# Placement of the within-chunk part of the RWKV output product in the step schedule

A Trainium2 kernel in raw Bass, reviewed for correctness before it was run.

## The reference

~~~python
import math
import jax, jax.numpy as jnp
from jax import lax
import numpy as np
D_MODEL = 1024
BATCH = 1
SEQ = 512
DEPTH = 2
N_GROUPS = 4
GROUP_WIDTH = D_MODEL // N_GROUPS
D_MIX = N_GROUPS * GROUP_WIDTH
HEAD_DIM = 64
N_HEADS_G = GROUP_WIDTH // HEAD_DIM
RWKV_LORA = 32
RWKV_DECAY_SCALE = math.exp(-0.5)
RWKV_LNX_EPS = 64e-5
RWKV_IN = 3 * GROUP_WIDTH + 2 * RWKV_LORA
RWKV_COLS = RWKV_IN + GROUP_WIDTH
BRANCH_COLS = 4 * GROUP_WIDTH
W_IN_COLS = RWKV_COLS + 3 * BRANCH_COLS
CONV_WIDTH = 3
MOBA_BLOCK = 256
MOBA_TOPK = 3
MOBA_QBLOCK = 128
RET_CHUNK = 128
REL_BUCKETS = 32
REL_MAX_DIST = 128
NORM_EPS = 1e-6
kernel_name = "hymba_style_rwkv7_conv_moba_retnet_hybrid"
def rmsnorm(x, w):
    xf = x.astype(jnp.float32)
    y = xf * lax.rsqrt(jnp.mean(xf * xf, axis=-1, keepdims=True) + NORM_EPS)
    return (y * w.astype(jnp.float32)).astype(x.dtype)
def token_shift(u):
    return jnp.pad(u, ((0, 0), (1, 0), (0, 0)))[:, :-1]
def rwkv7_time_mix(p, mu, w0, w2, a0, a2, k_k, k_a, r_k, lnx_w, lnx_b):
    B, T, _ = p.shape
    H, N, G, L = N_HEADS_G, HEAD_DIM, GROUP_WIDTH, RWKV_LORA
    p = p + (token_shift(p) - p) * mu
    r, k, v, wl, al = jnp.split(p, [G, 2 * G, 3 * G, 3 * G + L], axis=-1)
    decay = jnp.exp(-RWKV_DECAY_SCALE * jax.nn.sigmoid(w0 + jnp.tanh(wl) @ w2))
    a = jax.nn.sigmoid(a0 + al @ a2)
    kk = (k * k_k).reshape(B, T, H, N).astype(jnp.float32)
    kk = kk / jnp.maximum(jnp.sqrt(jnp.sum(kk * kk, axis=-1, keepdims=True)), 1e-12)
    k = k * (1.0 + (a - 1.0) * k_a)
    def heads(t):
        return t.reshape(B, T, H, N).astype(jnp.float32)
    rh, kh, vh = heads(r), heads(k), heads(v)
    to_time = lambda t: t.transpose(1, 0, 2, 3)
    xs = (to_time(rh), to_time(heads(decay)), to_time(kh), to_time(vh),
          to_time(kk), to_time(heads(a)))
    def step(state, inp):
        r_t, w_t, k_t, v_t, kk_t, a_t = inp
        s_kk = jnp.einsum('bhij,bhj->bhi', state, kk_t)
        state = (state * w_t[:, :, None, :]
                 - s_kk[..., None] * (kk_t * a_t)[:, :, None, :]
                 + v_t[..., None] * k_t[:, :, None, :])
        y_t = jnp.einsum('bhij,bhj->bhi', state, r_t)
        return state, y_t
    state0 = jnp.zeros((B, H, N, N), jnp.float32)
    _, y = lax.scan(step, state0, xs)
    y = y.transpose(1, 0, 2, 3)
    mean = jnp.mean(y, axis=-1, keepdims=True)
    var = jnp.mean(jnp.square(y - mean), axis=-1, keepdims=True)
    y = ((y - mean) * lax.rsqrt(var + RWKV_LNX_EPS)).reshape(B, T, G)
    y = y * lnx_w.astype(jnp.float32) + lnx_b.astype(jnp.float32)
    bonus = jnp.sum(rh * kh * r_k.astype(jnp.float32), axis=-1, keepdims=True) * vh
    y = y + bonus.reshape(B, T, G)
    return y.astype(p.dtype)
def short_conv_mix(p, conv_w):
    T = p.shape[1]
    b_gate, c_gate, h = jnp.split(p, 3, axis=-1)
    u = c_gate * h
    up = jnp.pad(u, ((0, 0), (CONV_WIDTH - 1, 0), (0, 0)))
    y = up[:, 0:T] * conv_w[0]
    for j in range(1, CONV_WIDTH):
        y = y + up[:, j:j + T] * conv_w[j]
    return b_gate * y
def t5_bucket(dist):
    max_exact = REL_BUCKETS // 2
    d_f = jnp.maximum(dist, 1).astype(jnp.float32)
    large = max_exact + (jnp.log(d_f / max_exact) / math.log(REL_MAX_DIST / max_exact)
                         * (REL_BUCKETS - max_exact)).astype(jnp.int32)
    large = jnp.minimum(large, REL_BUCKETS - 1)
    return jnp.where(dist < max_exact, dist, large)
def moba_attention(q, k, v, rel_bias):
    B, T, _ = q.shape
    H, Dh, BLK, QB = N_HEADS_G, HEAD_DIM, MOBA_BLOCK, MOBA_QBLOCK
    to_heads = lambda t: t.reshape(B, T, H, Dh).transpose(0, 2, 1, 3)
    q, k, v = to_heads(q) * (Dh ** -0.5), to_heads(k), to_heads(v)
    nb = -(-T // BLK)
    pad = nb * BLK - T
    kp = jnp.pad(k, ((0, 0), (0, 0), (0, pad), (0, 0))).reshape(B, H, nb, BLK, Dh)
    vp = jnp.pad(v, ((0, 0), (0, 0), (0, pad), (0, 0))).reshape(B, H, nb, BLK, Dh)
    k_mean = jnp.mean(kp, axis=3)
    gate = jnp.einsum('bhtd,bhnd->bhtn', q, k_mean).astype(jnp.float32)
    q_block = jnp.arange(T) // BLK
    fully_past = jnp.arange(nb)[None, :] < q_block[:, None]
    gate = jnp.where(fully_past, gate, -jnp.inf)
    ksel = min(MOBA_TOPK, nb)
    top_val, top_idx = lax.top_k(gate, ksel)
    sel_ok = jnp.isfinite(top_val)
    nqb = T // QB
    def to_items(t):
        X = t.shape[-1]
        return t.reshape(B, H, nqb, QB, X).transpose(0, 2, 1, 3, 4).reshape(B * nqb, H, QB, X)
    items = jnp.arange(B * nqb)
    bias_tab = rel_bias.T
    offs = jnp.arange(BLK)
    def one_item(args):
        item, q_i, idx_i, ok_i = args
        b = item // nqb
        qb = item % nqb
        kb = lax.dynamic_index_in_dim(kp, b, 0, keepdims=False)
        vb = lax.dynamic_index_in_dim(vp, b, 0, keepdims=False)
        k_sel = jax.vmap(lambda kh, ih: kh[ih])(kb, idx_i)
        v_sel = jax.vmap(lambda vh, ih: vh[ih])(vb, idx_i)
        ib = (qb * QB) // BLK
        k_own = lax.dynamic_index_in_dim(kb, ib, 1, keepdims=False)
        v_own = lax.dynamic_index_in_dim(vb, ib, 1, keepdims=False)
        q_pos = qb * QB + jnp.arange(QB)
        sel_pos = idx_i[..., None] * BLK + offs
        own_pos = ib * BLK + offs
        bias_sel = jax.vmap(lambda tab, bk: tab[bk])(bias_tab, t5_bucket(q_pos[None, :, None, None] - sel_pos))
        own_dist = q_pos[:, None] - own_pos[None, :]
        bias_own = bias_tab[:, t5_bucket(jnp.maximum(own_dist, 0))]
        s_sel = jnp.einsum('hqd,hqnkd->hqnk', q_i, k_sel) + bias_sel
        s_sel = jnp.where(ok_i[..., None], s_sel, -jnp.inf)
        s_own = jnp.einsum('hqd,hkd->hqk', q_i, k_own) + bias_own
        s_own = jnp.where((own_dist >= 0)[None], s_own, -jnp.inf)
        logits = jnp.concatenate([s_sel.reshape(H, QB, ksel * BLK), s_own], axis=-1).astype(jnp.float32)
        prob = jax.nn.softmax(logits, axis=-1).astype(v.dtype)
        p_sel = prob[..., :ksel * BLK].reshape(H, QB, ksel, BLK)
        p_own = prob[..., ksel * BLK:]
        return (jnp.einsum('hqnk,hqnkd->hqd', p_sel, v_sel)
                + jnp.einsum('hqk,hkd->hqd', p_own, v_own))
    out = lax.map(one_item, (items, to_items(q), to_items(top_idx), to_items(sel_ok)))
    out = out.reshape(B, nqb, H, QB, Dh).transpose(0, 1, 3, 2, 4).reshape(B, T, H * Dh)
    return out
def rotate_every_two(x, pos):
    half = x.shape[-1] // 2
    theta = 1.0 / (10000.0 ** jnp.linspace(0.0, 1.0, half))
    ang = pos[:, None] * theta[None, :]
    sin, cos = jnp.sin(ang).astype(x.dtype), jnp.cos(ang).astype(x.dtype)
    x1, x2 = x[..., 0::2], x[..., 1::2]
    return jnp.stack([x1 * cos - x2 * sin, x1 * sin + x2 * cos], axis=-1).reshape(x.shape)
def retention_chunkwise(q, k, v):
    B, T, _ = q.shape
    H, Dh, C = N_HEADS_G, HEAD_DIM, RET_CHUNK
    to_heads = lambda t: t.reshape(B, T, H, Dh).transpose(0, 2, 1, 3).astype(jnp.float32)
    pos = jnp.arange(T, dtype=jnp.float32)
    q = rotate_every_two(to_heads(q), pos)
    k = rotate_every_two(to_heads(k), pos) * (Dh ** -0.5)
    v = to_heads(v)
    log_gamma = jnp.log(1.0 - 2.0 ** (-5.0 - jnp.arange(H, dtype=jnp.float32)))
    idx = jnp.arange(C, dtype=jnp.float32)
    diff = idx[:, None] - idx[None, :]
    decay_intra = jnp.where(diff >= 0, jnp.exp(log_gamma[:, None, None] * jnp.maximum(diff, 0.0)), 0.0)
    q_decay = jnp.exp(log_gamma[:, None] * (idx + 1.0))[..., None]
    k_decay = jnp.exp(log_gamma[:, None] * (C - 1.0 - idx))[..., None]
    chunk_decay = jnp.exp(log_gamma * C)[:, None, None]
    nc = T // C
    chunks = lambda t: t.reshape(B, H, nc, C, Dh).transpose(2, 0, 1, 3, 4)
    def step(R, inp):
        qc, kc, vc = inp
        inner = jnp.einsum('bhnd,bhmd->bhnm', qc, kc) * decay_intra
        y = (jnp.einsum('bhnm,bhmd->bhnd', inner, vc)
             + jnp.einsum('bhnd,bhde->bhne', qc * q_decay, R))
        R = R * chunk_decay + jnp.einsum('bhmd,bhme->bhde', kc * k_decay, vc)
        return R, y
    R0 = jnp.zeros((B, H, Dh, Dh), jnp.float32)
    _, y = lax.scan(step, R0, (chunks(q), chunks(k), chunks(v)))
    y = y.transpose(1, 0, 3, 2, 4).reshape(B, T, H, Dh)
    y = y * lax.rsqrt(jnp.mean(y * y, axis=-1, keepdims=True) + NORM_EPS)
    return y.reshape(B, T, H * Dh)
def hybrid_layer(x, norm_w, w_in, w_out, rwkv_mu, rwkv_w0, rwkv_w2, rwkv_a0, rwkv_a2,
                 rwkv_k_k, rwkv_k_a, rwkv_r_k, rwkv_lnx_w, rwkv_lnx_b, conv_w, rel_bias):
    G = GROUP_WIDTH
    h = rmsnorm(x, norm_w)
    proj = h @ w_in
    p_rwkv, p_conv, p_moba, p_ret = jnp.split(
        proj, [RWKV_COLS, RWKV_COLS + BRANCH_COLS, RWKV_COLS + 2 * BRANCH_COLS], axis=-1)
    dt = proj.dtype
    y_rwkv = rwkv7_time_mix(p_rwkv[..., :RWKV_IN], rwkv_mu, rwkv_w0, rwkv_w2, rwkv_a0, rwkv_a2,
                            rwkv_k_k, rwkv_k_a, rwkv_r_k, rwkv_lnx_w, rwkv_lnx_b)
    y_rwkv = y_rwkv.astype(dt) * jax.nn.silu(p_rwkv[..., RWKV_IN:])
    y_conv = short_conv_mix(p_conv[..., :3 * G], conv_w).astype(dt) * jax.nn.silu(p_conv[..., 3 * G:])
    y_moba = moba_attention(p_moba[..., :G], p_moba[..., G:2 * G], p_moba[..., 2 * G:3 * G], rel_bias)
    y_moba = y_moba.astype(dt) * jax.nn.silu(p_moba[..., 3 * G:])
    y_ret = retention_chunkwise(p_ret[..., :G], p_ret[..., G:2 * G], p_ret[..., 2 * G:3 * G])
    y_ret = y_ret.astype(dt) * jax.nn.silu(p_ret[..., 3 * G:])
    y = jnp.concatenate([y_rwkv, y_conv, y_moba, y_ret], axis=-1)
    return x + y @ w_out
def setup_inputs(seed: int = 0) -> dict:
    key = jax.random.key(seed)
    ks = jax.random.split(key, 17)
    f32 = jnp.float32
    nrm = lambda k, shape: jax.random.normal(k, shape, f32)
    G, L = GROUP_WIDTH, RWKV_LORA
    return {
        "x": nrm(ks[0], (BATCH, SEQ, D_MODEL)),
        "norm_w": 1.0 + 0.02 * nrm(ks[1], (DEPTH, D_MODEL)),
        "w_in": nrm(ks[2], (DEPTH, D_MODEL, W_IN_COLS)) * D_MODEL ** -0.5,
        "w_out": nrm(ks[3], (DEPTH, D_MIX, D_MODEL)) * D_MIX ** -0.5,
        "rwkv_mu": jax.random.uniform(ks[4], (DEPTH, RWKV_IN), f32),
        "rwkv_w0": 0.5 * nrm(ks[5], (DEPTH, G)),
        "rwkv_w2": nrm(ks[6], (DEPTH, L, G)) * 0.5 * L ** -0.5,
        "rwkv_a0": 0.5 * nrm(ks[7], (DEPTH, G)),
        "rwkv_a2": nrm(ks[8], (DEPTH, L, G)) * 0.5 * L ** -0.5,
        "rwkv_k_k": 0.85 + 0.05 * nrm(ks[9], (DEPTH, G)),
        "rwkv_k_a": 1.0 + 0.05 * nrm(ks[10], (DEPTH, G)),
        "rwkv_r_k": 0.1 * nrm(ks[11], (DEPTH, N_HEADS_G, HEAD_DIM)),
        "rwkv_lnx_w": 1.0 + 0.02 * nrm(ks[12], (DEPTH, G)),
        "rwkv_lnx_b": 0.02 * nrm(ks[13], (DEPTH, G)),
        "conv_w": nrm(ks[14], (DEPTH, CONV_WIDTH, G)) * CONV_WIDTH ** -0.5,
        "rel_bias": 0.5 * nrm(ks[15], (REL_BUCKETS, N_HEADS_G)),
        "final_norm_w": 1.0 + 0.02 * nrm(ks[16], (D_MODEL,)),
    }
def reference(x, norm_w, w_in, w_out, rwkv_mu, rwkv_w0, rwkv_w2, rwkv_a0, rwkv_a2,
              rwkv_k_k, rwkv_k_a, rwkv_r_k, rwkv_lnx_w, rwkv_lnx_b, conv_w, rel_bias,
              final_norm_w):
    for l in range(DEPTH):
        x = hybrid_layer(x, norm_w[l], w_in[l], w_out[l], rwkv_mu[l], rwkv_w0[l], rwkv_w2[l],
                         rwkv_a0[l], rwkv_a2[l], rwkv_k_k[l], rwkv_k_a[l], rwkv_r_k[l],
                         rwkv_lnx_w[l], rwkv_lnx_b[l], conv_w[l], rel_bias)
    return rmsnorm(x, final_norm_w)
_drawn_inputs = setup_inputs
def setup_inputs(seed=0):
    import zlib
    import numpy as np
    out = dict(_drawn_inputs(seed))
    spreads = {}
    factors = {'rwkv_k_k': 8.0,
     'rwkv_lnx_w': 6.953,
     'rwkv_lnx_b': 6.882,
     'final_norm_w': 8.165,
     'rel_bias': 3.522}
    for name, (base, spread) in spreads.items():
        noise = np.random.default_rng([zlib.crc32(name.encode()), seed]).standard_normal(out[name].shape)
        drawn = base * np.exp(spread * noise) if base else spread * noise
        out[name] = __import__('jax').numpy.asarray(drawn.astype(out[name].dtype))
    for name, factor in factors.items():
        out[name] = (out[name] * factor).astype(out[name].dtype)
    return out
~~~

## The kernel before

This version passed the check below.

Parts that the change does not touch are left out, as marked.

~~~python
import math
from contextlib import ExitStack
import numpy as np
import concourse.bass as bass
from concourse import mybir
F32 = mybir.dt.float32
F32R = mybir.dt.float32r
I32 = mybir.dt.int32
U8 = mybir.dt.uint8
ALU = mybir.AluOpType
ACT = mybir.ActivationFunctionType
AX_X = mybir.AxisListType.X
P = 128
DEPTH = 2
T = 512
D = 1024
G = 256
HEADS = 4
N = 64
NT = T // P
KT = D // P
CH = 64
NCH = T // CH
MATS = NT * HEADS
LORA = 32
BUCKETS = 32
DECAY = math.exp(-0.5)
NORM_EPS = 1e-6
LNX_EPS = 64e-5
MASKED = -1e30
BLK = 16
RAW, HI, LO = 2, 4, 4
DIST = T + P
PITCH = CH * CH + CH
RWKV, CONV, MOBA, RET = 0, 1088, 2112, 3136
TILE_COLS = {"wa": 768, "rwkv_g0": 832, "rwkv_g1": 960}
for _base, _names in ((RWKV, ("r", "k", "v")), (CONV, ("cb", "cc", "ch", "conv_g")),
                      (MOBA, ("mq", "mk", "mv", "moba_g")), (RET, ("rq", "rk", "rv", "ret_g"))):
    for _i, _n in enumerate(_names):
        for _p in range(2):
            TILE_COLS[f"{_n}{_p}"] = _base + G * _i + P * _p
TILES = ["k0", "k1", "wa", "r0", "r1", "v0", "v1", "rwkv_g0", "rwkv_g1",
         "rq0", "rq1", "rk0", "rk1", "rv0", "rv1", "mv0", "mv1", "ret_g0", "ret_g1",
         "mq0", "mk0", "mq1", "mk1", "moba_g0", "moba_g1",
         "cc0", "cc1", "ch0", "ch1", "cb0", "cb1", "conv_g0", "conv_g1"]
LAST_TILE = TILES[-1]
WIDE = ("rv0", "rv1", "mv0", "mv1")
OUT_SLOTS = [f"out{q}" for q in range(8)]
OUT_EARLY = (0, 1, 2, 4, 5, 6)
STREAM = TILES + OUT_SLOTS
POOL_HIGH = ("mq1", "mk1", "moba_g0", "moba_g1")
HIGH_BEHIND = {"ret_g0": "mq0", "ret_g1": "mk0"}
def high_on_pool(i):
    return i < HI or STREAM[i % len(STREAM)] in POOL_HIGH
def highs_before(i, on_pool):
    return sum(high_on_pool(j) == on_pool for j in range(i))
MU, W0, A0, KKP, KAP, RKP, LNW, LNB, CONVW = 0, 7, 9, 11, 13, 15, 17, 19, 21
N_ROWS = 27
MU_ROW = {"r0": 0, "r1": 1, "k0": 2, "k1": 3, "v0": 4, "v1": 5, "wa": 6}
MUC, HW0, HA0, KA2, KA1 = 0, 7, 9, 11, 13
N_DER = 15
CONSTS = [("ident", 128), ("head_mean", 128), ("causal", 128),
          ("score_mask", 256), ("eye64", 64), ("k_decay", 16),
          ("chunk_reset", 512), ("cos", 512), ("sin", 512)]
COL, _at = {}, 0
for _n, _w in CONSTS:
    COL[_n] = (_at, _at + _w)
    _at += _w
N_CONST = _at
PARTS = ((0, 1), (2,), (3,))
UNITS = 2 * len(PARTS)
def chunk_place(c):
    return c ^ 1 if c // 2 % 2 else c
def slot(t, h):
    return (t % 2 * (NT // 2) + t // 2) * HEADS + h
IMAGE = [(j, odd, c) for j in range(2 * HEADS) for odd in range(2) for c in range(2)]
def unit_blocks(u):
    out, at = [], 0
    for qb in PARTS[u % len(PARTS)]:
        out.append((qb, at, (qb + 1) * P))
        at += (qb + 1) * P
    return out
def unit_first(u):
    return sum(2 * len(PARTS[v % len(PARTS)]) for v in range(u))
def layer_steps():
    s = [("k_pair",)]
    s += [("shift", "k0"), ("shift", "k1"), ("kk_input",), ("shift", "wa"), ("shift", "r0"), ("kk_square",),
          ("kk_norm",), ("kk_unit", 0), ("lora_tanh",), ("shift", "r1"), ("kk_unit", 1), ("lora",), ("shift", "v0"), ("decay_scan",), ("shift", "v1"),
          ("decay_exp",), ("factors", 0), ("gate", "rwkv", 0), ("factors", 1), ("gate", "rwkv", 1), ("factors", 2)]
    s += [("copy", "rq0"), ("copy", "rq1"), ("bonus",), ("rotate", "rq0"),
          ("copy", "rk0"), ("rotate", "rq1"), ("scores", 0), ("scores", 1), ("copy", "rk1"), ("rotate", "rk0"), ("to_rows", "v"), ("scores", 2),
          ("scores", 3), ("wide", 0, 0), ("wide", 0, 1), ("rotate", "rk1"), ("wide", 0, 2), ("wide", 0, 3),
          ("to_rows", "kap"), ("to_rows", "bet"), ("block_rows", 0), ("wide", 1, 0), ("wide", 1, 1), ("wide_out", 0), ("wide_out", 1),
          ("to_rows", "alp"), ("block_rows", 1), ("wide", 1, 2), ("wide", 1, 3), ("wide_out", 2), ("wide_out", 3), ("to_rows", "rk"),
          ("block_rows", 2)]
    last = [("gate", "ret", 0), ("gate", "ret", 1)] + [("copy", j) for j in ("mq0", "mk0", "mq1", "mk1")] + [("gate", "moba", 0), ("gate", "moba", 1)]
    last += [("conv_c", 0), ("conv_c", 1), ("conv_h", 0), ("conv_h", 1), ("conv_b", 0), ("conv_b", 1), ("gate", "conv", 0), ("gate", "conv", 1)]
    slots = 2 * len(last)
    mid, after = [[] for _ in range(slots)], [[] for _ in range(slots)]
    after[0] += [("retain_state",), ("retain_scores", 0), ("retain_scores", 1)]
    after[1] += [("centre_v",), ("inverse_eye",)]
    after[2] += [("retain_values",), ("retain_out", 0), ("retain_out", 1)]
    after[5] += [("ret_low",)]
    for i, step in [(INV0, ("inverse_x",)), (INV0, ("chunk_b",)),
                    (INV0 + 1, ("inverse_y",)), (INV0 + 1, ("inverse_yt",)),
                    (INV0 + 3, ("corner_x",)), (INV0 + 4, ("corner_t",)), (9, ("ret_stat",)), (10, ("chunk_uw",)),
                    (11, ("chunk_gh",)), (17, ("chunk_y1",)), (21, ("ln_square",)), (22, ("ln_var",))]:
        mid[i].append(step)
    for c in range(1, NCH - 1):
        if c % 2:
            mid[12 + c].insert(0, ("chain", c))
    after[9] += [("ret_root",), ("ret_recip", 0)]
    for u in range(UNITS + 1):
        if u > 0:
            mid[11 + 2 * u].append(("attend_turn", u - 1))
            after[11 + 2 * u].append(("attend_values", u - 1))
            if u % 3 == 0:
                after[11 + 2 * u].append(("attend_out", u // 3 - 1))
        if u in (1, 2, 3):
            after[11 + 2 * u].append(("chain", 2 * u))
        if u < UNITS:
            (after[11 + 2 * u] if u else mid[10]).append(("attend_scores", u))
            (mid[12 + 2 * u] if u else after[11]).append(("attend_norm", u))
    mid[15].insert(1, ("chunk_q",))
    mid[16].append(("queries",))
    after[19].append(("chunk_y",))
    for i, step in [(10, ("ret_recip", 1)), (11, ("ret_recip", 2)), (12, ("ret_recip", 3)), (13, ("ret_finish", 0)), (14, ("ret_finish", 1)),
                    (21, ("conv_taps", 0)), (24, ("conv_taps", 1)), (22, ("ln_recip", 0)), (23, ("ln_recip", 1)), (25, ("ln_recip", 2)), (26, ("ln_recip", 3)),
                    (26, ("ln_scale", 0)), (27, ("ln_scale", 1)), (28, ("rwkv_finish", 0))]:
        after[i].append(step)
    for i in range(slots):
        step, job = last[i // 2], project_name(last[i // 2])
        s += [("quarter", job, 2 * (i % 2))] + mid[i] + [("quarter", job, 2 * (i % 2) + 1)]
        if i < slots - 1:
            s += [step] * (i % 2) + after[i]
    s += [("split_y", k) for k in Y_ORDER[:4]] + [("rwkv_finish", 1), ("split_y", 0), last[-1], ("conv_out", 0), ("split_y", 1), ("conv_out", 1)]
    s += [("split_y", k) for k in Y_ORDER[6:]] + [("out", q) for q in range(5)] + [("out_end",)]
    return s
INV0 = 4
def project_name(step):
    kind = step[0]
    if kind == "gate":
        return f"{step[1]}_g{step[2]}"
    if kind in ("conv_c", "conv_h", "conv_b"):
        return {"conv_c": "cc", "conv_h": "ch", "conv_b": "cb"}[kind] + str(step[1])
    return step[1]
Y_ORDER = [6, 7, 4, 5, 0, 1, 2, 3]
ROW_ORDER = [3, 2, 0, 1]
STEPS = layer_steps()
def bank_jobs():
    turns = [(f"h{t}{a}", 4 + (2 * t + a) % 4, 1) for t in range(NT) for a in range(2)]
    pro = [("nw0", 2, 0), ("nw1", 3, 0)] + turns + [("params0", 4, 1), ("params1", 5, 1)]
    layer = []
    projections = []
    def proj(name, readers, bank=None):
        if name not in projections:
            at = bank if bank is not None else 2 if name == "wa" else (len(projections) - (len(projections) > 2)) % 2
            layer.append((name, at, readers))
            projections.append(name)
    turn = [0]
    def any6(name, readers=1, banks=(2, 3, 4, 5, 6, 7)):
        layer.append((name, banks[turn[0] % len(banks)], readers))
        turn[0] += 1
    for step in STEPS:
        kind = step[0]
        if kind == "k_pair":
            proj("k0", 2), proj("k1", 2)
        elif kind == "quarter":
            proj(step[1], 2 if "_g" in step[1] else 1)
        elif kind == "shift":
            proj(step[1], 2)
        elif kind == "copy":
            proj(step[1], 1)
        elif kind == "gate":
            proj(f"{step[1]}_g{step[2]}", 2)
        elif kind == "kk_square":
            any6("kk0"), any6("kk1")
        elif kind == "lora":
            for n in ("zw0", "za0", "zw1", "za1"):
                any6(n)
        elif kind == "bonus":
            any6("bonus0"), any6("bonus1")
        elif kind == "to_rows":
            for p in range(2):
                any6(f"rows_{step[1]}{p}", 1, (2, 3) if step[1] == "v" else (4, 5, 6, 7))
        elif kind == "scores":
            for hh in range(2):
                any6(f"scores{step[1]}{hh}", 1, (2, 3, 4, 5, 6, 7) if step[1] < 2 else (4, 5, 6, 7))
        elif kind == "wide":
            if step[1] == 0:
                proj(f"wide{step[2]}", 2, step[2])
        elif kind == "inverse_x":
            layer += [(f"x{BLK}_0", 5, 1), (f"x{BLK}_1", 6, 1)]
        elif kind == "inverse_y":
            layer += [(f"y{BLK}_0", 5, 1), (f"y{BLK}_1", 6, 1)]
        elif kind == "inverse_yt":
            layer += [(f"yt{BLK}_0", 7, 1), (f"yt{BLK}_1", 2, 1)]
        elif kind == "corner_x":
            layer += [("corner_x0", 6, 1), ("corner_x1", 7, 1)]
        elif kind == "corner_t":
            layer += [("corner_t0", 5, 1), ("corner_t1", 6, 1)]
        elif kind == "attend_scores":
            layer += [(f"s{step[1]}_{hh}", 2 + hh, 1) for hh in range(2)]
        elif kind == "attend_turn":
            layer += [(f"pt{step[1]}_{hh}", 2 + hh, 1) for hh in range(2)]
        elif kind == "attend_values":
            if step[1] % len(PARTS) == 0:
                layer.append((f"moba_y{step[1] // len(PARTS)}", 4, 1))
        elif kind == "chunk_b":
            layer += [("b0", 2, 1), ("b1", 3, 1)]
        elif kind == "chunk_uw":
            layer += [(f"uw{t}", (7, 5, 6, 4)[t], 1) for t in range(NT)]
        elif kind == "chunk_gh":
            layer += [("g0", 5, 1), ("g1", 6, 1), ("h0", 7, 1), ("h1", 4, 1)]
        elif kind == "chunk_q":
            layer += [("q0", 6, 1), ("q1", 5, 1)]
        elif kind == "chunk_y1":
            layer += [("y0", 5, 1), ("y1", 6, 2)]
        elif kind == "chain":
            layer.append((f"chain{step[1]}", 7, 1))
        elif kind == "retain_scores":
            layer += [(f"rs{2 * step[1] + hh}", (2, 5)[step[1]] + hh, 1) for hh in range(2)]
        elif kind == "retain_values":
            layer += [("ret_y0", 4, 1), ("ret_y1", 7, 1)]
        elif kind == "retain_state":
            layer.append(("ret_state", 4, 1))
        elif kind == "ln_var":
            layer += [("var0", 7, 1), ("var1", 5, 1)]
        elif kind == "ret_stat":
            layer += [("ret_ms0", 2, 1), ("ret_ms1", 3, 1)]
        elif kind == "out":
            if step[1] % 4 == 0:
                layer += [(f"o{step[1] // 4}_{t}", t if step[1] else 4 + t, 1) for t in range(NT)]
        elif kind == "out_end":
            layer += turns
    return pro, layer
def trunk_kernel(nc, x, norm_w, w_in, w_out, rwkv_mu, rwkv_w0, rwkv_w2, rwkv_a0, rwkv_a2, rwkv_k_k,
                 rwkv_k_a, rwkv_r_k, rwkv_lnx_w, rwkv_lnx_b, conv_w, rel_bias, final_norm_w,
                 consts, level_masks, ret_eps, x_scratch, bias_scratch, a_scratch, t_scratch, tt_scratch, out):
    pro, per_layer = bank_jobs()
    place = {}
    full_count, read_count = [0] * 8, [0] * 8
    for part, names in (("pro", pro), ("layer", per_layer)):
        if part == "layer":
            pro_full, pro_read = list(full_count), list(read_count)
            full_count, read_count = [0] * 8, [0] * 8
        for name, bank, readers in names:
            place[part, name] = (bank, full_count[bank], read_count[bank], readers)
            full_count[bank] += 1
            read_count[bank] += readers
    lay_full, lay_read = full_count, read_count
    def locate(name, layer):
        part = "pro" if layer < 0 else "layer"
        bank, nf, nr, readers = place[part, name]
        if part != "pro":
            nf += pro_full[bank] + layer * lay_full[bank]
            nr += pro_read[bank] + layer * lay_read[bank]
        return bank, nf, nr, readers
    with ExitStack() as ctx:
        def sb(name, shape, dt=F32):
            return ctx.enter_context(nc.sbuf_tensor(name, shape, dt))
        bank = [ctx.enter_context(nc.psum_tensor(f"bank{i}", [P, 512], F32)) for i in range(8)]
        XY = sb("x_or_y", [P, KT, T])
        act_hi = sb("act_hi", [P, KT, T], F32R)
        act_lo = sb("act_lo", [P, KT, T], F32R)
        w_raw = sb("w_raw", [P, RAW, KT, P])
        w_hi = sb("w_hi", [P, HI, KT, P], F32R)
        w_lo = sb("w_lo", [P, LO, KT, P], F32R)
        PG = 1040
        pages = sb("pages", [P, 25 * PG])
        cst = sb("constants", [P, N_CONST])
        lmask = sb("level_mask", [P, CH], U8)
        bias = sb("bias", [P, HEADS, T])
        par = sb("params", [P, DEPTH, N_ROWS])
        der = sb("params_derived", [P, DEPTH, N_DER])
        lora_w = sb("lora_w", [4 * LORA, DEPTH, P])
        small = sb("small", [P, 36])
        w_end = sb("chunk_decay", [P, 2, NCH])
        v_sum = sb("v_sum", [P, MATS])
        stat_hi = sb("stat_hi", [P, 2, T], F32R)
        stat_lo = sb("stat_lo", [P, 2, T], F32R)
        mean_r = sb("head_mean_r", [P, P], F32R)
        units = sb("units", [P, 3])
        def page(i, n=1):
            return pages[:, i * PG:(i + n - 1) * PG + 1024]
        def pair(i):
            return page(i).rearrange("p (a t) -> p a t", a=2)
        def half(i, j):
            return pages[:, i * PG + 512 * j:i * PG + 512 * (j + 1)]
        def const(name):
            a, b = COL[name]
            return cst[:, a:b]
        ident, head_mean = const("ident"), const("head_mean")
        one, norm_eps, lnx_eps = (units[:, i:i + 1] for i in range(3))
        R, K, V, TH, TA, KN, PI = (pair(i) for i in (0, 1, 2, 3, 4, 5, 7))
        Pd = pages[:, 6 * PG:7 * PG].rearrange("p (a c t) -> p a c t", a=2, c=NCH)
        AR = pages[:, 8 * PG:8 * PG + 2048].rearrange("p (x a t) -> p x a t", x=2, a=2)
        WA = page(10)[:, 0:T]
        WLOW, WSUM = half(10, 1)[0:2 * LORA], half(24, 1)[0:2 * LORA]
        KF = pair(24)
        RRAW = pair(24)
        BA = pages[:, 11 * PG:11 * PG + 2048].rearrange("p (m x i) -> p m x i", m=MATS, x=2)
        rows = {n: page(i).rearrange("p (t c) -> p t c", t=NT)
                for n, i in (("bet", 13), ("kap", 14), ("v", 15), ("mv", 2), ("rv", 23), ("rk", 20))}
        SC = pages[:, 16 * PG:16 * PG + MATS * 256].rearrange("p (m c) -> p m c", m=MATS)
        MQ, MK = pair(4), pair(7)
        Ti, TiT = (page(i).rearrange("p (s j c) -> p s j c", s=2, j=2 * HEADS) for i in (3, 5))
        Xe = XY[:, 4:6].rearrange("p s (j c) -> p s j c", c=CH)
        Xq = XY[:, 2].rearrange("p (s j c) -> p s j c", s=2, c=CH // 2)
        RQ, RK = pair(21), pair(22)
        bias_rows = pages[:, 21 * PG:21 * PG + HEADS * DIST].rearrange("p (h c) -> p h c", h=HEADS)
        bias_table = pages[:, 21 * PG + HEADS * DIST:21 * PG + HEADS * DIST + BUCKETS * HEADS].rearrange("p (b h) -> p b h", h=HEADS)
        x_rows = XY[:].rearrange("p k t -> p (k t)").rearrange("p (t c) -> p t c", c=D)
        h_rows = lambda t, a: half(13 + t, a)
        norm_row = page(10)[0:1]
        first_pair = pages[:, 0:2 * D].rearrange("p (k r c) -> p k r c", k=KT, r=2)
        par_rows = page(24)[0:N_ROWS, 0:DEPTH * P].rearrange("r (l c) -> r l c", l=DEPTH)
        mask_words = page(11)[:, 0:CH].bitcast(I32)
        A_blk, T_blk, TT_blk, AT_prod = (page(6)[:, 256 * i:256 * (i + 1)].rearrange("p (i j) -> p i j", i=BLK) for i in range(4))
        zeros = pages[:, 9 * PG:10 * PG]
        eps_page = page(10)
        norm_next = page(2)
        row_sum, row_scale, row_max = small[:, 0:4], small[:, 4:8], small[:, 20:24]
        mean_sq, root, rms = small[:, 8:12], small[:, 12:16], small[:, 16:20]
        first_sq, sq_base = small[:, 28:32], small[:, 32:36]
        UW = pages[:, 21 * PG:21 * PG + 2048].rearrange("p (m x i) -> p m x i", m=MATS, x=2)
        GT, HP, ST = (page(i).rearrange("p (a c i) -> p a c i", a=2, c=NCH) for i in (5, 3, 6))
        RSB = (pair(1), XY[:, 2:4])
        PB, PT = pair(1), pair(10)
        Y1 = pair(24)
        y_chunks = page(24).rearrange("p (n c i) -> p n c i", c=2, i=CH)
        CU = pages[:, 23 * PG:24 * PG].rearrange("p (a t) -> p a t", a=2)
        CA = pair(12)
        RST = half(24, 1)[:, 0:2 * 3 * N].rearrange("p (a c i) -> p a c i", a=2, c=NT - 1)
        LNS, RY, RSQ = pair(11), pair(8), pair(24)
        sem = {}
        def s(name):
            if name not in sem:
                sem[name] = ctx.enter_context(nc.semaphore(name))
# ... lines 340 to 342 left out
        SIGNALS = {
# ... lines 344 to 519 left out
        def _(pool):
# ... lines 521 to 525 left out
            H = KT // 2
# ... lines 527 to 553 left out
        def _(pe):
# ... lines 555 to 584 left out
            for layer in range(DEPTH):
# ... lines 586 to 836 left out
                def chunk_uw():
# ... lines 838 to 841 left out
                    for j, odd, c in IMAGE:
# ... lines 843 to 848 left out
                        if h == HEADS - 1 and c:
                            end(ins, f"uw{t}", layer)
                def chunk_gh():
                    for t in range(NT):
                        pe.wait_ge(*read(f"uw{t}", layer))
# ... lines 854 to 858 left out
                def chunk_q():
                    by_chunk("q")
                def chunk_y1():
                    by_chunk("y")
                def by_chunk(what):
                    U, W = UW[:, :, 0, :], UW[:, :, 1, :]
# ... lines 865 to 886 left out
                def chain(c):
# ... lines 888 to 898 left out
                    end(ins, f"chain{c}", layer)
                def chunk_y():
                    pe.wait_ge(*read(f"chain{NCH - 2}", layer))
                    for c in range(2):
# ... lines 903 to 934 left out
                def retain_values():
# ... lines 936 to 943 left out
                    for p in range(2):
# ... lines 945 to 952 left out
                        end(ins, f"ret_y{p}", layer)
                def ln_var():
                    for p in range(2):
                        pe.wait_ge(*at("ln_split", layer, p + 1))
# ... lines 957 to 998 left out
                run = dict(k_pair=k_pair, quarter=quarter, wide=wide, shift=shift, copy=copy, gate=gate, conv_c=conv_c, conv_h=conv_h,
                           conv_b=conv_b, kk_square=kk_square, lora=lora, bonus=bonus, to_rows=to_rows, scores=scores,
                           inverse_x=inverse_x, inverse_y=inverse_y, inverse_yt=inverse_yt, corner_x=corner_x, corner_t=corner_t, attend_scores=attend_scores,
                           attend_turn=attend_turn, attend_values=attend_values, chunk_b=chunk_b, chunk_uw=chunk_uw, chunk_gh=chunk_gh, chunk_q=chunk_q, chunk_y1=chunk_y1,
                           chain=chain, chunk_y=chunk_y, retain_state=retain_state, retain_scores=retain_scores, retain_values=retain_values,
                           ln_var=ln_var, ret_stat=ret_stat, out=out, out_end=out_end)
                for name, *args in STEPS:
                    if name in run:
                        run[name](*args)
        @block.scalar
        def _(act):
# ... lines 1010 to 1042 left out
            for layer in range(DEPTH):
# ... lines 1044 to 1205 left out
                def chunk_uw():
                    for t in range(NT):
                        act.wait_ge(*full(f"uw{t}", layer))
                        go(UW[:, t * HEADS:(t + 1) * HEADS, :, :],
                           ps(f"uw{t}", layer)[:, :].rearrange("p (m x i) -> p m x i", m=HEADS, x=2), ACT.Copy)\
                            .then_inc(done(f"uw{t}", layer), 1)
                def chunk_y():
                    act.wait_ge(*at("y_ret", layer))
                    for c in range(2):
# ... lines 1215 to 1231 left out
                def ln_scale(p):
                    act.wait_ge(*at("ln_scaled", layer, p + 1))
                    go(Y1[:, p, :], Y1[:, p, :], ACT.Identity, scale=par[:, layer, LNW + p:LNW + p + 1], bias=par[:, layer, LNB + p:LNB + p + 1])\
                        .then_inc(s("ln_affine"), 1)
                def ln_square():
                    for p in range(2):
                        for c in range(2):
# ... lines 1239 to 1241 left out
                        go(LNS[:, p, :], Y1[:, p, :], ACT.Square).then_inc(s("ln_sq"), 1)
                def ln_var():
                    for p in range(2):
                        act.wait_ge(*full(f"var{p}", layer))
# ... lines 1246 to 1292 left out
                run = dict(wide=wide, wide_out=wide_out, shift=shift, kk_input=kk_input, kk_norm=kk_norm, lora_tanh=lora_tanh, lora=lora, factors=factors,
                           decay_exp=decay_exp, gate=gate, copy=copy, to_rows=to_rows,
                           inverse_eye=inverse_eye, inverse_y=inverse_y, inverse_yt=inverse_yt, corner_t=corner_t, attend_scores=attend_scores, attend_turn=attend_turn, conv_c=conv_c, conv_h=conv_h, conv_b=conv_b, chunk_b=chunk_b,
                           chunk_uw=chunk_uw, chunk_y=chunk_y, retain_state=retain_state, retain_out=retain_out,
                           ln_square=ln_square, ln_scale=ln_scale, ln_var=ln_var, ret_root=ret_root, split_y=split_y, out=out, out_end=out_end)
                for name, *args in STEPS:
                    if name in run:
                        run[name](*args)
        @block.vector
        def _(dve):
# ... lines 1303 to 1347 left out
            for layer in range(DEPTH):
# ... lines 1349 to 1527 left out
                chunk_ps = lambda j: ps(j, layer)[:, :].rearrange("p (a t i) -> p a t i", a=2, i=N)
                def chunk_gh():
                    we = w_end[:].rearrange("p a (t x) -> p a t x", x=2)
                    for c in range(2):
# ... lines 1532 to 1552 left out
                def chain(c):
# ... lines 1554 to 1557 left out
                    ins.then_inc(done(f"chain{c}", layer), 1)
                def chunk_y():
                    dve.wait_ge(*full("y1", layer))
                    dve.tensor_copy(y_chunks[head_rows(1), :, 1, :], ps("y1", layer)[head_rows(0), :].rearrange("p (n i) -> p n i", i=CH)).then_inc(done("y1", layer), 1)
# ... lines 1562 to 1656 left out
                run = dict(shift=shift, kk_input=kk_input, ret_low=lambda: stat_low("ret", RSQ),
                           ln_square=lambda: stat_low("ln", LNS), kk_unit=kk_unit, decay_scan=decay_scan, factors=factors, bonus=bonus,
                           gate=gate, scores=scores, block_rows=block_rows, inverse_x=inverse_x, corner_x=corner_x, rotate=rotate,
                           attend_scores=attend_scores, attend_norm=attend_norm, attend_out=attend_out, conv_c=conv_c, conv_h=conv_h, conv_taps=conv_taps, conv_b=conv_b,
                           conv_out=conv_out, chunk_gh=chunk_gh, queries=queries, chain=chain, chunk_y=chunk_y,
                           wide_out=wide_out, retain_state=retain_state, retain_scores=retain_scores, centre_v=centre_v, ret_stat=ret_stat, ret_recip=ret_recip, ret_finish=ret_finish,
                           ln_recip=ln_recip, ln_scale=ln_scale, rwkv_finish=rwkv_finish, split_y=split_y,
# ... lines 1664 to 1667 left out
def shape_constants():
# ... lines 1669 to 1679 left out
    c["chunk_reset"] = np.tile(pos % CH != 0, (P, 1))
# ... lines 1681 to 1696 left out
_INS = ["x", "norm_w", "w_in", "w_out", "rwkv_mu", "rwkv_w0", "rwkv_w2", "rwkv_a0", "rwkv_a2", "rwkv_k_k",
        "rwkv_k_a", "rwkv_r_k", "rwkv_lnx_w", "rwkv_lnx_b", "conv_w", "rel_bias", "final_norm_w"]
def kernel(**inputs):
# ... lines 1700 to 1704 left out
    def give(name, a):
        a = _np.ascontiguousarray(a)
        arrays[f"in_{name}_dram"] = a
        args.append(nc.dram_tensor(f"in_{name}_dram", a.shape, mybir.dt.from_np(a.dtype), kind="ExternalInput").ap())
# ... lines 1709 to 1712 left out
    args.append(nc.dram_tensor("x_scratch", (NT, P, D), F32, kind="Internal").ap())
    args.append(nc.dram_tensor("bias_scratch", (HEADS, P, DIST + 1), F32, kind="Internal").ap())
    for n in ("a_scratch", "t_scratch", "tt_scratch"):
        args.append(nc.dram_tensor(n, (2 * MATS, PITCH), F32, kind="Internal").ap())
    args.append(nc.dram_tensor("out_0_dram", (1, T, D), F32, kind="ExternalOutput").ap())
# ... lines 1718 to 1721 left out
~~~

## The change

The RWKV output of a layer is built in PSUM from two parts: a within-chunk part (`chunk_y1`) and a part that needs the chained chunk states (`chunk_y`). The change takes `chunk_y1` out of the middle of slot 17 and issues it directly before `chunk_y` after slot 19. TensorE then runs the attention turn, the last chain link and the projection quarters of slots 17 to 19 without that block of matmuls in front of them. Bank jobs and semaphore counts are derived from `STEPS`, so they should follow the new order by themselves.

~~~diff
--- before.py
+++ after.py
@@ -103,9 +103,9 @@
     after[5] += [("ret_low",)]
     for i, step in [(INV0, ("inverse_x",)), (INV0, ("chunk_b",)),
                     (INV0 + 1, ("inverse_y",)), (INV0 + 1, ("inverse_yt",)),
                     (INV0 + 3, ("corner_x",)), (INV0 + 4, ("corner_t",)), (9, ("ret_stat",)), (10, ("chunk_uw",)),
-                    (11, ("chunk_gh",)), (17, ("chunk_y1",)), (21, ("ln_square",)), (22, ("ln_var",))]:
+                    (11, ("chunk_gh",)), (21, ("ln_square",)), (22, ("ln_var",))]:
         mid[i].append(step)
     for c in range(1, NCH - 1):
         if c % 2:
             mid[12 + c].insert(0, ("chain", c))
@@ -122,9 +122,9 @@
             (after[11 + 2 * u] if u else mid[10]).append(("attend_scores", u))
             (mid[12 + 2 * u] if u else after[11]).append(("attend_norm", u))
     mid[15].insert(1, ("chunk_q",))
     mid[16].append(("queries",))
-    after[19].append(("chunk_y",))
+    after[19] += [("chunk_y1",), ("chunk_y",)]
     for i, step in [(10, ("ret_recip", 1)), (11, ("ret_recip", 2)), (12, ("ret_recip", 3)), (13, ("ret_finish", 0)), (14, ("ret_finish", 1)),
                     (21, ("conv_taps", 0)), (24, ("conv_taps", 1)), (22, ("ln_recip", 0)), (23, ("ln_recip", 1)), (25, ("ln_recip", 2)), (26, ("ln_recip", 3)),
                     (26, ("ln_scale", 0)), (27, ("ln_scale", 1)), (28, ("rwkv_finish", 0))]:
         after[i].append(step)
~~~

## The check

The check is the build for the chip, then a run in the instruction-level simulator with its race detector on. The run must end, and the outputs must be finite and agree with the reference within bounds. The ways it can end:

A. it passes
B. a data race: two accesses to the same memory (SBUF, PSUM or DRAM) that nothing orders, a PSUM bank conflict among them
C. a semaphore race: a wait that different increments can meet, or an increment or clear that is not ordered with a wait and can change what the wait sees
D. deadlock or hang: instructions wait on each other for ever, whether the build finds the cycle, the simulator stops, or the run times out
E. NaN or inf turns up in an output or on the way
F. wrong values: finite, but they differ from the reference by more than the check allows
G. a read of memory that was never written or still holds another tile's data, or an access out of bounds
H. the build refuses the kernel: no space, an operand or instruction that the hardware rules do not allow, or a check of the builder such as low-precision accumulation
I. the chip stops the program with an error

## The review, before the run

**What moves.** `chunk_y1` appears in TensorE's `run` table. It is absent from ScalarE's table and from the visible part of VectorE's. The move therefore changes TensorE's instruction order and the job list of `bank_jobs`; the other two compute streams look unchanged.

New order on TensorE:
- Slot 17: `chain 5`, `attend_turn 2`, a quarter, `conv_c 0`, `attend_values 2`, `chain 6`, `attend_scores 3`.
- Slots 18 and 19: quarters, `attend_turn 3`, `conv_c 1`.
- After slot 19: `attend_values 3`, `attend_scores 4`, `chunk_y1`, `chunk_y`.

**Banks 5 and 6.** `("y0", 5, 1), ("y1", 6, 2)` are entered at the step's position, so counts change only if another job on these banks is crossed.
- Bank 5 in a layer's second half: rs2, x16_0, y16_0, corner_t0, uw1, g0, q1, y0, var1, o0_1.
- Bank 6: rs3, x16_1, y16_1, corner_x0, corner_t1, uw2, g1, q0, y1, o0_2.
- Jobs crossed by the move: pt2 and pt3 plus s3 and s4 (banks 2 and 3), moba_y1 (bank 4), chain6 (bank 7), and projections (banks 0 and 1).

None is on 5 or 6. Every `locate` value for y0, y1 and var1 is therefore the same as before, in both layers.

**Accumulation.** The Trainium skill's PSUM page says a `first_mm` matmul clears written-bits for the whole bank over the quadrants it writes. Between `chunk_y1` and `chunk_y` no TensorE write to banks 5 or 6 existed before, and none exists now. The group is opened and continued in the same order, and matmuls complete in order. Values and bits are unchanged.

**Late reads of the inputs (write after read).** `by_chunk` takes U and W from `UW` (pages 21-22). It presumably also reads `SC` (16-19) and the v rows (15).
- Writers active in slots 17-19 appear to target PB/PT (pages 1, 10), ST (6), the convolution's CU/CA (23, 12) and XY. None overlaps those inputs.
- CA lies on the second half of BA, which seems to be consumed by `chunk_uw` at slot 10.
- `h_rows` (13-16) are rewritten only at the layer's end.
- Y1, on page 24, is written by `chunk_y`'s readers after the banks are full.

**Waits that later steps may have inherited.** `chunk_y1` must wait for the q banks to be read by VectorE's `queries`. TensorE steps that used to follow that wait now precede it.
- `attend_turn 2`: turns 0 and 1 run the same code ahead of the old position, so their waits must be their own.
- `chain 6`: links 1 to 5 already ran before the old position.
- `attend_scores 3`: this is the first use of mq1/mk1. ScalarE copies them at slots 9 and 11, before its `attend_turn 0`, whose result TensorE has to await.
- `chunk_y` still follows `chunk_y1`, so the wait on `queries` still precedes it, and it keeps `pe.wait_ge(*read(f"chain{NCH - 2}", layer))`.

**Deadlock.** The visible y consumers wait in `chunk_y`, for example `dve.wait_ge(*full("y1", layer))`, and come after both halves either way. `queries` (slot 16) needs q0/q1 from `chunk_q` (slot 15), both earlier. No visible wait in slots 17-19 names a result of `chunk_y1`. TensorE reaches it after `attend_scores 4`, which depends on softmax work already in flight.

**Semaphores.** y1 keeps two readers, ScalarE and VectorE, each incrementing once. The next job on bank 6 waits for the full count. No semaphore gains a writer in the visible code.

**Shapes, dtypes, numerics, space.** Unchanged; no tile or operand is edited.

**Least trusted place.** The hidden body of `by_chunk` and the `SIGNALS` table. If `by_chunk("y")` raised a named signal that a step in slots 17-19 awaits, the move would deadlock. If some writer of its inputs were ordered only by a TensorE event in those slots, it would race. Nothing in the page map or the `run` tables suggests either.

Chances: A 89%, B 4%, C 1%, D 3%, E 0.5%, F 1.5%, G 0.5%, H 0.3%, I 0.2%.

Forecast: A.

## The result

The version failed with a data race.

~~~text
PsumBankConflict: PSUM bank conflict (core 0): PE WRITE(bank6) and the earlier PE WRITE(bank6) both use PSUM bank 6, partitions 64-95, and nothing orders them: the earlier instruction is PE instruction #1427 and engine PE is only synchronized with PE instructions through #1351. PSUM collision: two Tensor Engine matmuls from different row tiles (stationary operands at SBUF partitions 64 and 0, tiling mode 64x64) write the same PSUM bank quadrant (partitions 64-127 and 64-127) without ordering. The PE array runs different row tiles of one tiling mode concurrently; on trn2 this is NRT error 1004 (PSUM_COLLISION) at 4 or more fp32 columns per matmul and silently wrong sums at 1-2 columns. Order the two with a semaphore wait, or put them on different banks. (neuron-cc's scheduler fences such pairs, in a pass concourse does not run; Tile serializes the accesses to each PSUM bank.)
Prior Instruction I-2483 :  PE Matmult out=[dt.float32@bank6_set+33216:[[512, 64], [1, 64]]] in=[dt.float32@pages_set+1684416:[[26000, 64], [1, 64]], dt.float32@pages_set+1687632:[[26000, 64], [1, 64]]] start_tensor_calc=False stop_tensor_calc=False tile_size=(64, 64) tile_position=(64, 64) 
Current Instruction I-2491 :  PE Matmult wait:S[bank5_read]>=15 out=[dt.float32@bank6_set+32768:[[512, 64], [1, 64]]] in=[dt.float32@pages_set+9408:[[26000, 64], [1, 64]], dt.float32@pages_set+6304:[[26000, 64], [1, 64]]] start_tensor_calc=False stop_tensor_calc=True tile_size=(64, 64) tile_position=(0, 64) 
~~~

## The repair

A later version passed the same check. Against the failing version:

~~~diff
--- before.py
+++ after.py
@@ -110,26 +110,29 @@
         if c % 2:
             mid[12 + c].insert(0, ("chain", c))
     after[9] += [("ret_root",), ("ret_recip", 0)]
     for u in range(UNITS + 1):
         if u > 0:
             mid[11 + 2 * u].append(("attend_turn", u - 1))
             after[11 + 2 * u].append(("attend_values", u - 1))
             if u % 3 == 0:
                 after[11 + 2 * u].append(("attend_out", u // 3 - 1))
-        if u in (1, 2, 3):
+        if u in (1, 2):
             after[11 + 2 * u].append(("chain", 2 * u))
         if u < UNITS:
             (after[11 + 2 * u] if u else mid[10]).append(("attend_scores", u))
+        if u == 3:
+            after[11 + 2 * u] += [("chunk_y1",), ("chain", 2 * u)]
+        if u < UNITS:
             (mid[12 + 2 * u] if u else after[11]).append(("attend_norm", u))
     mid[15].insert(1, ("chunk_q",))
     mid[16].append(("queries",))
-    after[19] += [("chunk_y1",), ("chunk_y",)]
+    after[19].append(("chunk_y",))
     for i, step in [(10, ("ret_recip", 1)), (11, ("ret_recip", 2)), (12, ("ret_recip", 3)), (13, ("ret_finish", 0)), (14, ("ret_finish", 1)),
                     (21, ("conv_taps", 0)), (24, ("conv_taps", 1)), (22, ("ln_recip", 0)), (23, ("ln_recip", 1)), (25, ("ln_recip", 2)), (26, ("ln_recip", 3)),
                     (26, ("ln_scale", 0)), (27, ("ln_scale", 1)), (28, ("rwkv_finish", 0))]:
         after[i].append(step)
     for i in range(slots):
         step, job = last[i // 2], project_name(last[i // 2])
         s += [("quarter", job, 2 * (i % 2))] + mid[i] + [("quarter", job, 2 * (i % 2) + 1)]
         if i < slots - 1:
             s += [step] * (i % 2) + after[i]
~~~

## Which parts matter

Each of these was run through the same check:

- only the part of the repair at lines 123 to 123 (from `(mid[12 + 2 * u] if u else after[11]).append(("attend_norm", u))`) of the failing version: deadlocked ("DeadlockException: Deadlock detected! / simulate(): machine quiescent with 44 timeline(s) still parked — deadlock: /   core 0 I-166: parked on SemWait { wait: SyncWait { sync_type: semaphore, id: 130, ant_name: Some("w_split"), wait_mode: sem_ge_imm, wait_value: Some(31), wait_reg: None }, receive_overhead_ns: 0 }")
- the repair without its part at lines 119 to 119 (from `if u in (1, 2, 3):`) of the failing version: deadlocked ("DeadlockException: Deadlock detected! / simulate(): machine quiescent with 44 timeline(s) still parked — deadlock: /   core 0 I-166: parked on SemWait { wait: SyncWait { sync_type: semaphore, id: 130, ant_name: Some("w_split"), wait_mode: sem_ge_imm, wait_value: Some(31), wait_reg: None }, receive_overhead_ns: 0 }")
- the repair without its part at lines 126 to 126 (from `after[19] += [("chunk_y1",), ("chunk_y",)]`) of the failing version: deadlocked ("DeadlockException: Deadlock detected! / simulate(): machine quiescent with 20 timeline(s) still parked — deadlock: /   core 0 I-166: parked on SemWait { wait: SyncWait { sync_type: semaphore, id: 130, ant_name: Some("w_split"), wait_mode: sem_ge_imm, wait_value: Some(31), wait_reg: None }, receive_overhead_ns: 0 }")

## Why

**The fault.** The change deletes `(17, ("chunk_y1",))` and writes `after[19] += [("chunk_y1",), ("chunk_y",)]`. The two halves of the y group now follow one another on TensorE with no wait between them that covers the first half.

**The two instructions.** `pages` has 26000 columns (25 × 1040).
- I-2483 reads columns 20416 (inside `SC`, from 16640) and 23632 (inside `UW`, from 21840) at partition 64. That is `chunk_y1`. Its tile position is (64, 64).
- I-2491 reads column 9408 (in `AR`, which begins at 8320) and column 6304 (64 into `ST`, page 6) at partition 0. That is `chunk_y`. Its tile position is (0, 64).

Both write bank 6, partitions 64-127, from different row tiles. The Trainium skill's PSUM page says software must keep such writes apart. In-order completion does not: row tiles run concurrently, so a later matmul can be writing while an earlier one still is.

**Which waits exist.** `chunk_y` has `pe.wait_ge(*read(f"chain{NCH - 2}", layer))`. With `NCH = 8` this is `chain` 6.
- Before the change, `chunk_y1` stood in slot 17's mid list and `chain` 6 in slot 17's after list. TensorE matmuls complete in order, so VectorE's read of `chain` 6 also proved that `chunk_y1` had finished.
- After the change, `chain` 6 precedes `chunk_y1`. The same wait proves nothing about it.

The wait printed on I-2491, `S[bank5_read]>=15`, does not help either. Reads of bank 5 are 3 in the prologue (two `h` turns and `params1`). The first layer then adds za0, scores01, scores31, rows_bet1, rows_rk1, rs2, x16_0, y16_0, corner_t0, uw1, g0 and q1, which makes 15. The fifteenth is the read of q1, the job just before y0 on that bank, and so older than `chunk_y1`'s output. Hence PE is synchronized only through #1351, while the earlier write is #1427.

**The repair.** It puts `("chunk_y1",)` directly before `("chain", 6)` in slot 17's after list and leaves `chunk_y` alone after slot 19. The wait on `chain` 6's read again covers every `chunk_y1` matmul. This is a cure: a real completion, passed through VectorE, orders the two halves.

All its edits form one move. Line 123 adds `chunk_y1` and `chain` 6 in the new place, line 119 removes the old `chain` 6, and line 126 removes the late `chunk_y1`. Each partial run leaves a step listed twice:
- line 123 alone: `chunk_y1` and `chain` 6 twice;
- without line 119: `chain` 6 twice;
- without line 126: `chunk_y1` twice.

All three deadlock. `place[part, name]` keeps only the last entry of a name, so the first copy would use counts that already include its own job. In the third case, if the first `chunk_y1` waits for its bank, it would wait for a read of y0. That read belongs to the one `chunk_y`, later in TensorE's order. This is an inference; the printed `w_split` wait does not show the first stuck pair. Read this way, the deadlocks come from the duplication and say nothing more about the bank conflict.

**Not settled.** The repair also moves `chain` 6 behind `attend_scores` 3. No run shows whether that is needed. Placing `chunk_y1` just before `chain` 6 with `chain` 6 left in its old place should order the writes too (not run). Which step #1351 belongs to is not shown.

## On a chip

It could do harm on a chip: the Trainium skill's PSUM page reports that two TensorE writes from different row tiles of one tiling mode into one bank and quadrant raise error 1004 at four or more fp32 columns, and these matmuls, both in tiling mode 64x64, write 64. Whether the two overlap in a given run depends on timing, and no chip run is shown.

## The review in hindsight

The step that failed is under "Accumulation": "The group is opened and continued in the same order, and matmuls complete in order." It took TensorE program order as enough between two writes of one bank, and checked only that no third write came between. It never asked which row tiles the two halves use.

The layouts hint at it. `UW` and `SC` are held per matrix, so a contraction runs over the 64 positions of one chunk and its partition half follows chunk parity. `ST` and `AR` hold two heads per 128 partitions, so there the half follows the head. One output can thus receive matmuls from both row tiles.

The second miss is in the waits. The review wrote that `chunk_y` "keeps `pe.wait_ge(*read(f"chain{NCH - 2}", layer))`". Its own order list shows `chain 6` in slot 17, now ahead of `chunk_y1`. It asked what steps inherited from `chunk_y1`'s waits, but not what `chunk_y` inherited from having `chain` 6 between the halves.

The conclusion that the counts for banks 5 and 6 do not change was right, and the tool's wait value agrees with the order listed for bank 5.

## What to carry to other kernels

When a step moves within one engine's stream, check which waits used to stand between it and the next writer of its PSUM bank; a wait that was put there for data may also have been the only fence. On TensorE, program order does not separate writes from different row tiles of one tiling mode to one bank and quadrant: compare the tiling modes and the partitions where the stationary operands start. A wait covers only matmuls issued no later than the one whose completion it reports, so a producer moved behind that one loses its cover although the wait line is unchanged.
